# A change to a kernel

A Trainium2 kernel in raw Bass. Each change is traced through the code before it is run; then its result is given, and at the end why.

## The inputs

From the reference program:

~~~python
D_MODEL = 1024
BATCH = 1
SEQ = 512
DEPTH = 1
N_HEADS = 8
HEAD_DIM = 64
V_DIM = 2 * HEAD_DIM
QK_WIDTH = N_HEADS * 2 * HEAD_DIM
ATTN_WIDTH = N_HEADS * V_DIM
Q_BLOCK = 128
SSM_WIDTH = D_MODEL // 2
SSM_GROUP = 16
SSM_GROUPS = SSM_WIDTH // SSM_GROUP
SSM_STATE = 64
DT_MIN = 1e-3
DT_MAX = 1e-1
D_FF = 4 * D_MODEL
N_BUCKETS = 32
MAX_DISTANCE = 128
EPS = 1e-6
IN_WIDTH = 2 * QK_WIDTH + ATTN_WIDTH + SSM_WIDTH + 2 * D_MODEL
SPLITS = [QK_WIDTH, 2 * QK_WIDTH, 2 * QK_WIDTH + ATTN_WIDTH,
          2 * QK_WIDTH + ATTN_WIDTH + SSM_WIDTH,
          2 * QK_WIDTH + ATTN_WIDTH + SSM_WIDTH + D_MODEL]
kernel_name = 'hybrid_diffattn_s5_gated_block'
~~~

The reference program's inputs, by name, type and shape:

~~~text
x: float32 [1, 512, 1024]
g_mix: float32 [1, 1024]
w_in: float32 [1, 1024, 5632]
lambda_q1: float32 [1, 64]
lambda_k1: float32 [1, 64]
lambda_q2: float32 [1, 64]
lambda_k2: float32 [1, 64]
subln_g: float32 [1, 128]
rel_bias: float32 [32, 8]
ssm_a_re: float32 [1, 32, 64]
ssm_a_im: float32 [1, 32, 64]
ssm_log_dt: float32 [1, 32]
ssm_b_re: float32 [1, 32, 64, 16]
ssm_b_im: float32 [1, 32, 64, 16]
ssm_c_re: float32 [1, 32, 16, 64]
ssm_c_im: float32 [1, 32, 16, 64]
ssm_d: float32 [1, 512]
w_glu: float32 [1, 512, 2048]
w_out: float32 [1, 1024, 1024]
g_mlp: float32 [1, 1024]
w1: float32 [1, 1024, 4096]
w2: float32 [1, 4096, 1024]
g_final: float32 [1024]
~~~

## The kernel

This version passes the check below. Parts that the changes do not touch are left out, as marked.

~~~python
import math
from contextlib import ExitStack
import numpy as np
import concourse.bass as bass
from concourse import mybir
from concourse.alu_op_type import AluOpType as ALU
ACT = mybir.ActivationFunctionType
F32 = mybir.dt.float32
F32R = mybir.dt.float32r
P = 128
SEQ, D_MODEL = 512, 1024
N_HEADS, HEAD_DIM, V_DIM = 8, 64, 128
SSM_WIDTH, SSM_GROUP, SSM_GROUPS, SSM_STATE = 512, 16, 32, 64
D_FF = 4096
N_BUCKETS, MAX_DISTANCE = 32, 128
EPS = 1e-6
LAM_INIT = 0.8 - 0.6 * math.exp(-0.3 * 0)
MASKED = -1e30
TOK = SEQ // P
KT = D_MODEL // P
UT = SSM_WIDTH // P
PAIRS = SSM_GROUPS // 2
HALF = SEQ // 2
BIAS_W = 640
BLOCKS = N_HEADS * TOK
RING = 4
U_SSM, U_V, U_GA, U_QK, U_GS, U_GLU, U_OUT, U_MLP = 0, 4, 12, 20, 36, 44, 52, 60
N_UNITS = U_MLP + 64
COL_Q, COL_K, COL_V, COL_U, COL_GA, COL_GS = 0, 1024, 2048, 3072, 3584, 4608
B_SCORE, B_WT, B_O, B_QK, B_Y, B_BU, B_T = 0, 2, 3, 4, 5, 6, 4
def bucket_onehot():
    rel = SEQ - 1 - np.arange(BIAS_W)
    n = np.maximum(rel, 0)
    exact = N_BUCKETS // 2
    large = exact + (np.log(np.maximum(n, 1).astype(np.float32) / np.float32(exact)).astype(np.float32)
                     / np.float32(math.log(MAX_DISTANCE / exact)) * np.float32(N_BUCKETS - exact)).astype(np.int32)
    bucket = np.where(n < exact, n, np.minimum(large, N_BUCKETS - 1))
    return ((bucket[None, :] == np.arange(N_BUCKETS)[:, None]) & (rel >= 0)[None, :]).astype(np.float32)
def build(nc, x, g_mix, w_in, lambda_q1, lambda_k1, lambda_q2, lambda_k2, subln_g, rel_bias,
# ... lines 40 to 43 left out
    at = {"next": base}
    def sb(name, shape, dt=F32, offset=None):
        size = 4 * int(np.prod(shape[1:]))
        if offset is None:
            offset = at["next"]
            at["next"] += (size + 31) // 32 * 32
        at[name] = offset
        return nc.alloc_sbuf_tensor_at(name, list(shape), dt, offset=offset)
    def sem(name):
        return ctx.enter_context(nc.semaphore(name))
    ident = sb("ident", [P, P])
# ... lines 55 to 59 left out
    mixA = sb("mixA", [P, TOK, D_MODEL])
    V = sb("V", [P, TOK, D_MODEL])
    uT = sb("uT", [P, UT, SEQ])
    E_re = sb("E_re", [P, PAIRS, HALF])
    BT = sb("BT", [P, 2, 2, UT, P])
    CT = sb("CT", [P, PAIRS, 2, 2, 32])
# ... lines 66 to 77 left out
    cols = sb("cols", [P, 2 * KT + UT])
# ... lines 79 to 82 left out
    rstd = sb("rstd", [P, 3, TOK])
# ... lines 84 to 93 left out
    assert at["next"] <= nc.sbuf_usable_end, (at["next"], nc.sbuf_usable_end)
    pt = at["qT"]
    prm = sb("prm", [PAIRS, 20, P], offset=pt)
    b_nat = sb("b_nat", [P, 2, PAIRS, SSM_GROUP], offset=pt + 10240)
    c_nat = sb("c_nat", [P, 2, UT, 2, SSM_STATE], offset=pt + 12288)
    c_pk = sb("c_pk", [P, 2, PAIRS, SSM_GROUP], offset=pt + 16384)
    oneh = sb("oneh", [N_BUCKETS, BIAS_W], offset=pt + 18432)
    frow = sb("frow", [N_HEADS, BIAS_W], offset=pt + 20992)
    lamv = sb("lamv", [P, 2, 2, HEAD_DIM], offset=at["rt"] + 11264)
    cols_nat = sb("cols_nat", [2 * KT + UT, P], offset=pt + 23552)
    bb = sb("bb", [P, 2, PAIRS, 32], offset=at["rt"])
    bt = sb("bt", [P, 4, PAIRS, SSM_GROUP], offset=at["rt"] + 4096)
    rb = sb("rb", [N_BUCKETS, N_HEADS], offset=at["rt"] + 8192)
    dtt = sb("dtt", [PAIRS, 2, 2], offset=at["rt"] + 8256)
    em = sb("em", [P, 2, PAIRS, HALF // 2], offset=at["mixA"])
    scaled_ident = sb("scaled_ident", [P, TOK, P], offset=at["V"] + 8192)
    mixS = sb("mixS", [P, TOK, D_MODEL], offset=at["V"])
    gT_hi = sb("gT_hi", [P, UT, SEQ], F32R, offset=at["qT"])
    gT_lo = sb("gT_lo", [P, UT, SEQ], F32R, offset=at["bias"])
    zt = sb("zt", [P, 2, SEQ], offset=at["Pm"] + 4096)
    junk = sb("junk", [P, D_MODEL], offset=at["wT"])
    x2 = sb("x2", [P, TOK, D_MODEL], offset=at["E_im"])
    fT_hi = sb("fT_hi", [P, 2, KT, SEQ], F32R, offset=at["mixA"])
    fT_lo = sb("fT_lo", [P, 2, KT, SEQ], F32R, offset=at["mixA"] + 32768)
    fr = sb("fr", [P, 2, SEQ], offset=at["rt"])
    fs = sb("fs", [P, 2, SEQ], offset=at["rt"] + 4096)
    xg = sb("xg", [P, TOK, 512], offset=at["rt"])
    gfin = sb("gfin", [P, D_MODEL], offset=at["st"])
    assert at["fT_lo"] + 32768 <= at["E_im"]
    ps = ctx.enter_context(nc.psum_tensor("ps", [P, 8, 512], F32))
    g1_col, g2_col, d_col = cols[:, 0:KT], cols[:, KT:2 * KT], cols[:, 2 * KT:2 * KT + UT]
    frow_dram = nc.dram_tensor("frow_dram", [N_HEADS, P, BIAS_W], F32, kind="Internal").ap()
    x_in = [sem(f"x_in{t}") for t in range(TOK)]; cols_in = sem("cols_in"); x_again = sem("x_again"); out_stored = sem("out_stored")
    consts_in = sem("consts_in"); prm_in = sem("prm_in"); gfin_in = sem("gfin_in")
    frow_out = sem("frow_out"); frow_done = sem("frow_done"); frow_mm = sem("frow_mm")
    bias_in = [sem(f"bias_in{i}") for i in range(2)]
    raw_in = [sem(f"raw_in{i}") for i in range(RING)]
    w_hi_done = sem("w_hi_done"); w_lo_done = sem("w_lo_done"); unit_used = sem("unit_used")
    ident_set = sem("ident_set"); tiles_set = sem("tiles_set")
    x_squared = [sem(f"x_squared{t}") for t in range(TOK)]; x_sq = sem("x_sq"); ms_sum = sem("ms_sum"); scale_ready = sem("scale_ready"); x_rt = sem("x_rt"); x_rstd = sem("x_rstd"); scale_set = sem("scale_set")
    turned = sem("turned"); hT_hi_done = sem("hT_hi_done"); hT_lo_done = sem("hT_lo_done")
    u_copied = sem("u_copied")
    nat_ready = sem("nat_ready"); nat_copied = sem("nat_copied"); nat_added = sem("nat_added")
    gates_done = sem("gates_done"); zt_used = sem("zt_used")
    cols_turned = sem("cols_turned"); cols_copied = sem("cols_copied")
    prep = sem("prep"); lam_dots = sem("lam_dots"); args_ready = sem("args_ready"); prm_ready = sem("prm_ready"); prm_copied = sem("prm_copied"); prep_act = sem("prep_act"); prm_turned = sem("prm_turned")
    table = sem("table"); bb_ready = sem("bb_ready"); bb_turned = sem("bb_turned")
    BT_ready = sem("BT_ready"); c_turned = sem("c_turned"); c_packed = sem("c_packed")
    bu_ready = sem("bu_ready"); bu_read = sem("bu_read"); ssm_step = sem("ssm_step"); states_done = sem("states_done")
    y_ready = sem("y_ready"); y_done = sem("y_done"); gelu_done = sem("gelu_done")
    gT_hi_done = sem("gT_hi_done"); gT_lo_done = sem("gT_lo_done")
    qk_copied = sem("qk_copied")
    score_ready = sem("score_ready"); score_read = sem("score_read"); nmax_ready = sem("nmax_ready")
    exp_done = sem("exp_done"); att_step = sem("att_step"); wT_ready = sem("wT_ready")
    wT_copied = sem("wT_copied"); pv_done = sem("pv_done"); o_squared = sem("o_squared")
    o_gated = sem("o_gated"); rsub_step = sem("rsub_step"); mixed_done = sem("mixed_done")
    f_relu = sem("f_relu"); f_hi_done = sem("f_hi_done")
    f_sq = sem("f_sq"); f_lo_done = sem("f_lo_done"); out_ready = sem("out_ready"); gained = sem("gained")
    NAT_OUT, NAT_END = 2 * TOK, 12 * TOK
    block = ctx.enter_context(nc.Block())
    def col_unit(w, c0):
        return w[:, c0:c0 + P].rearrange("(k p) n -> p k n", p=P)
    def row_unit(w, r0, c0):
        return w[r0:r0 + 2 * P, c0:c0 + 512].rearrange("(k p) n -> p k n", p=P)
    def unit_source(u):
        if u < U_V:
            return col_unit(w_in, COL_U + P * u)
        if u < U_GA:
            return row_unit(w_in, 256 * ((u - U_V) % 4), COL_V + 512 * ((u - U_V) // 4))
        if u < U_QK:
            return row_unit(w_in, 256 * ((u - U_GA) % 4), COL_GA + 512 * ((u - U_GA) // 4))
        if u < U_GS:
            return col_unit(w_in, ((u - U_QK) % 2) * COL_K + P * ((u - U_QK) // 2))
# ... lines 167 to 178 left out
    MLP_ORDER = [("up", 0), ("up", 1), ("down", 0), ("up", 2), ("down", 1), ("up", 3), ("down", 2), ("down", 3)]
# ... lines 180 to 192 left out
    def gate_bank(c, t):
        return B_QK if c == 4 else t
    def turn_bank(g, k):
        return (B_T + k) % 8 if g == 0 else B_T + k % 4
    def wait_rows(eng, c, t):
        if t < TOK - 1:
            eng.wait_ge(nat_ready, (TOK - 1) * c + t + 1)
        else:
            eng.wait_ge(unit_used, last_unit(c) + 1)
    FIRST_D = 4
    def slot_parts(n):
        total = 3 * (PAIRS - FIRST_D)
        return [(FIRST_D + p // 3, p % 3) for p in range(total * n // BLOCKS, total * (n + 1) // BLOCKS)]
    def slot_units(n):
        h, i = n // TOK, n % TOK
        if i % 2 == 0 and h < N_HEADS - 1:
            return [U_QK + 2 * (h + 1) + i // 2 + 2]
        return {BLOCKS - 5: [U_GS + 2], BLOCKS - 1: [U_GS + 4, U_GS + 5]}.get(n, [])
    @block.sync
    def _(sp):
        for t in range(TOK):
            sp.dma_start(mixA[:, t, :], x[0, P * t:P * t + P, :]).then_inc(x_in[t], 16)
        def load_raw(u):
            if u >= RING:
                sp.wait_ge(w_lo_done, u - RING + 1)
            dst = raw[:, u % RING, :]
            src = unit_source(u)
            sp.dma_start(dst.rearrange("p (k n) -> p k n", k=src.shape[1]), src).then_inc(raw_in[u % RING], 16)
        def load_bias(h):
            if h >= 2:
                sp.wait_ge(score_read, 2 * TOK * (h - 1))
            else:
                sp.wait_ge(BT_ready, 4)
                sp.wait_ge(c_packed, 4)
                sp.wait_ge(table, 1)
                sp.wait_ge(frow_done, 16)
            src = bass.AP(frow_dram.tensor, h * P * BIAS_W + P - 1, [[BIAS_W - 1, P], [1, SEQ]])
            sp.dma_start(bias[:, h % 2, :], src).then_inc(bias_in[h % 2], 16)
        for u in range(RING):
            load_raw(u)
        for src, dst in ((ssm_log_dt[0].rearrange("(i two) -> i two", two=2), dtt[:, 0, :]),
                         (ssm_a_re[0].rearrange("(i two) s -> i (two s)", two=2), prm[:, 0, :]),
                         (ssm_a_im[0].rearrange("(i two) s -> i (two s)", two=2), prm[:, 1, :])):
            sp.dma_start(dst, src).then_inc(prm_in, 16)
        for src, dst in ((bass.AP(subln_g.tensor, 0, [[0, P], [1, V_DIM]]), gsub[:, :]),
                         (bass.AP(lambda_q1.tensor, 0, [[0, P], [1, HEAD_DIM]]), lamv[:, 0, 0, :]),
                         (bass.AP(lambda_k1.tensor, 0, [[0, P], [1, HEAD_DIM]]), lamv[:, 0, 1, :]),
                         (bass.AP(lambda_q2.tensor, 0, [[0, P], [1, HEAD_DIM]]), lamv[:, 1, 0, :]),
                         (bass.AP(lambda_k2.tensor, 0, [[0, P], [1, HEAD_DIM]]), lamv[:, 1, 1, :]),
                         (rel_bias, rb[:, :]), (onehot, oneh[:, :]),
                         (ssm_b_re[0].rearrange("(i two) s h -> (two s) i h", two=2), b_nat[:, 0, :, :]),
                         (ssm_b_im[0].rearrange("(i two) s h -> (two s) i h", two=2), b_nat[:, 1, :, :]),
                         (ssm_c_re[0].rearrange("(t g) h s -> (g h) t s", g=8), c_nat[:, 0, :, 0, :]),
                         (ssm_c_re[0].rearrange("(t g) h s -> (g h) t s", g=8), c_nat[:, 0, :, 1, :]),
                         (ssm_c_im[0].rearrange("(t g) h s -> (g h) t s", g=8), c_nat[:, 1, :, 0, :]),
                         (ssm_c_im[0].rearrange("(t g) h s -> (g h) t s", g=8), c_nat[:, 1, :, 1, :])):
            sp.dma_start(dst, src).then_inc(consts_in, 16)
        for u in range(RING, N_UNITS):
            load_raw(u)
            if u == U_GA + 4:
                load_bias(0)
                load_bias(1)
            if U_QK + 6 <= u < U_QK + 6 + 2 * (N_HEADS - 2) and u % 2 == 0:
                load_bias((u - U_QK - 6) // 2 + 2)
            if u == U_OUT:
                sp.wait_ge(y_done, UT)
                for t in range(TOK):
                    sp.dma_start(x2[:, t, :], x[0, P * t:P * t + P, :]).then_inc(x_again, 16)
                sp.dma_start(gfin[:, :], bass.AP(g_final.tensor, 0, [[0, P], [1, D_MODEL]])).then_inc(gfin_in, 16)
        for t in range(TOK):
            sp.wait_ge(out_ready, 2 * t + 2)
            sp.dma_start(out[0, P * t:P * t + P, :], x2[:, t, :]).then_inc(out_stored, 16)
        sp.wait_ge(out_stored, 16 * TOK)
    N_PRM, N_CONST, N_COLS = 3, 13, 3
    STEPS = 12
    def add_states(i, eng, add):
        eng.wait_ge(ssm_step, STEPS * i + 11)
        add(st[:, 0, :], rt[:, 0, :], rt[:, 2, :], ALU.subtract).then_inc(states_done, 1)
        eng.wait_ge(ssm_step, STEPS * i + 12)
        add(st[:, 1, :], st[:, 1, :], rt[:, 3, :], ALU.add).then_inc(states_done, 1)
    @block.gpsimd
    def _(pool):
        nc.gpsimd.memset(ident[:, :], 0.0).then_inc(ident_set, 1)
        nc.gpsimd.memset(eps_t[:, :], EPS).then_inc(tiles_set, 1)
        nc.gpsimd.memset(halfpi[:, :], math.pi / 2).then_inc(tiles_set, 1)
        pool.wait_ge(ident_set, 1)
        nc.gpsimd.affine_select(out=ident[:, :], in_=ident[:, :], compare_op=ALU.not_equal, fill=1.0,
                                base=0, pattern=[[-1, P]], channel_multiplier=1).then_inc(ident_set, 1)
        nc.gpsimd.memset(bb[:, :, :, :], 0.0).then_inc(tiles_set, 1)
        nc.gpsimd.memset(CT[:, :, :, :, :], 0.0).then_inc(tiles_set, 1)
        nc.gpsimd.memset(E_re[:, :, 0:1], 1.0).then_inc(tiles_set, 1)
        nc.gpsimd.memset(E_im[:, :, 0:1], 0.0).then_inc(tiles_set, 1)
        def split_lo(u):
            pool.wait_ge(w_hi_done, u + 1)
            nc.gpsimd.tensor_tensor(w_lo[:, u % RING, :], raw[:, u % RING, :],
                                    w_hi[:, u % RING, :].bitcast(F32), ALU.subtract).then_inc(w_lo_done, 1)
        for u in range(U_QK + 4):
            split_lo(u)
        for n in range(BLOCKS):
            for u in slot_units(n):
                split_lo(u)
            for i, part in slot_parts(n):
                if part == 2 and i < PAIRS - 1:
                    add_states(i, pool, nc.gpsimd.tensor_tensor)
            if n == BLOCKS - 5:
                split_lo(U_GS + 3)
        for u in range(U_GS + 6, N_UNITS):
            split_lo(u)
    @block.scalar
    def _(act):
        def col(src):
            return src.rearrange("(k p) -> k p", p=P)
        for src, dst in ((col(g_mix[0]), cols_nat[0:KT, :]), (col(g_mlp[0]), cols_nat[KT:2 * KT, :]),
                         (col(ssm_d[0]), cols_nat[2 * KT:, :])):
            act.dma_start(dst, src).then_inc(cols_in, 16)
        act.wait_ge(tiles_set, 2)
        nc.scalar.activation(osq[:, 0:1], eps_t[:, :], ACT.Sqrt)
        for t in range(TOK):
            if t % 2 == 0:
                act.wait_ge(x_in[t], 16)
                nc.scalar.activation(V[:, 0, :], mixA[:, t, :], ACT.Square,
                                     accum_out=ms[:, 0, 0, t:t + 1]).then_inc(x_squared[t], 1)
            act.wait_ge(x_squared[t], 1)
            nc.scalar.activation(ms[:, 0, 1, t:t + 1], ms[:, 0, 0, t:t + 1], ACT.Sqrt, bias=eps_t[:, :],
                                 scale=1.0 / D_MODEL).then_inc(x_rt, 1)
        def split_hi(u):
            if u >= N_UNITS:
                return
            act.wait_ge(raw_in[u % RING], 16 * (u // RING + 1))
            if u >= RING:
                act.wait_ge(unit_used, u - RING + 1)
            nc.scalar.activation(w_hi[:, u % RING, :], raw[:, u % RING, :], ACT.Identity).then_inc(w_hi_done, 1)
        def turn_hi(g, k, gain):
            act.wait_ge(turned, KT * g + k + 1)
            kw = {} if gain is None else {"scale": gain[:, k:k + 1]}
            nc.scalar.activation(hT_hi[:, k, :], ps[:, turn_bank(g, k), :], ACT.Identity, **kw).then_inc(hT_hi_done, 1)
        act.wait_ge(cols_turned, 1)
        nc.scalar.activation(cols[:, :], ps[:, 0, 0:2 * KT + UT], ACT.Identity).then_inc(cols_copied, 1)
        split_hi(0)
        act.wait_ge(cols_copied, 1)
        for k in range(KT):
            turn_hi(0, k, g1_col)
            if k == 2:
                split_hi(1)
        for u in range(U_SSM, U_V):
            split_hi(u + 2)
            if u == 0:
                act.wait_ge(prm_in, 16 * N_PRM)
                nc.scalar.activation(dtt[:, 1, :], dtt[:, 0, :], ACT.Exp).then_inc(prep_act, 1)
                act.wait_ge(args_ready, 1)
                nc.scalar.activation(prm[:, 4, :], prm[:, 2, :], ACT.Exp).then_inc(prep_act, 1)
                act.wait_ge(lam_dots, 2)
                nc.scalar.activation(nlam[:, 2:4], nlam[:, 0:2], ACT.Exp).then_inc(prep_act, 1)
            if u == 1:
                act.wait_ge(args_ready, 3)
                nc.scalar.activation(prm[:, 6, :], prm[:, 8, :], ACT.Sin).then_inc(prep_act, 1)
                nc.scalar.activation(prm[:, 5, :], prm[:, 9, :], ACT.Sin, bias=halfpi[0:PAIRS, :],
                                     scale=-1.0).then_inc(prep_act, 1)
            act.wait_ge(unit_used, U_SSM + u + 1)
            nc.scalar.activation(uT[:, u, :], ps[:, 4 + u, :], ACT.Identity).then_inc(u_copied, 1)
        act.wait_ge(frow_out, 2)
        act.dma_start(frow_dram, frow[:, :].unsqueeze(1).to_broadcast([N_HEADS, P, BIAS_W])).then_inc(frow_done, 16)
        def copy_c():
            for ri in range(2):
                act.wait_ge(c_turned, ri + 1)
                for g2 in range(2):
                    rows = slice(64 * g2, 64 * g2 + 64)
                    src = ps[rows, 4 + ri, :].rearrange("p (t j g h) -> p (t j) g h", t=UT, g=2, h=SSM_GROUP)
                    nc.scalar.activation(c_pk[rows, ri, :, :], src[:, :, g2, :], ACT.Identity).then_inc(c_packed, 1)
        def copy_bb(half):
            for n in (2 * half, 2 * half + 1):
                act.wait_ge(bb_turned, n + 1)
                nc.scalar.activation(BT[:, n // 2, n % 2, :, :].rearrange("p t s -> p (t s)"),
                                     ps[:, 6 + n % 2, :], ACT.Identity).then_inc(BT_ready, 1)
        for u in range(U_V, U_QK):
            split_hi(u + 2)
# ... lines 369 to 374 left out
            if last:
                for t in range(TOK):
                    wait_rows(act, c, t)
                    if c < 2:
                        nc.scalar.activation(V[:, t, 512 * c:512 * c + 512], ps[:, t, :],
                                             ACT.Identity).then_inc(nat_copied, 1)
                    else:
                        if c == 2:
                            act.wait_ge(table, 1)
                        nc.scalar.activation(mixA[:, t, 512 * (c - 2):512 * (c - 1)], ps[:, t, :], ACT.Tanh,
                                             scale=0.5).then_inc(nat_copied, 1)
        def copy_qk(v):
            act.wait_ge(unit_used, U_QK + v + 1)
            h = v // 2
            if h >= 2:
                act.wait_ge(score_ready, TOK * (h - 1))
            if v == 0:
                act.wait_ge(table, 1)
                act.wait_ge(frow_done, 16)
            dst = (qT, kT)[v % 2][:, h % 2, :]
            nc.scalar.activation(dst, ps[:, B_QK, :], ACT.Identity,
                                 scale=(HEAD_DIM ** -0.5 if v % 2 == 0 else 1.0)).then_inc(qk_copied, 1)
        def exps(n):
            L = P * (n % TOK + 1)
            act.wait_ge(nmax_ready, n + 1)
            for m in range(2):
                nc.scalar.activation(Pm[:, n % 2, m, 0:L], Pm[:, n % 2, m, 0:L], ACT.Exp,
                                     bias=nmx[:, n % 2, m:m + 1],
                                     accum_out=sums[:, n % 2, m:m + 1]).then_inc(exp_done, 1)
        def copy_wT(n):
            L = P * (n % TOK + 1)
            act.wait_ge(wT_ready, n + 1)
            if n >= 2:
                act.wait_ge(pv_done, n - 1)
            nc.scalar.activation(wT[:, n % 2, 0:L], ps[:, B_WT, 0:L], ACT.Identity).then_inc(wT_copied, 1)
        def square_o(h):
            act.wait_ge(pv_done, TOK * (h + 1))
            for i in range(TOK):
                n = TOK * h + i
                if n >= 1:
                    act.wait_ge(o_squared, n)
                nc.scalar.activation(osq[:, :], ps[:, B_O, P * i:P * i + P], ACT.Square,
                                     scale=rinv[:, n % 8, 0:1],
                                     accum_out=ssq[:, i, h:h + 1]).then_inc(o_squared, 1)
        def gate_tanh(c, t):
            wait_rows(act, c, t)
            nc.scalar.activation(mixS[:, t, 512 * (c - 4):512 * (c - 3)], ps[:, gate_bank(c, t), :], ACT.Tanh,
                                 scale=0.5).then_inc(nat_copied, 1)
        for v in range(2):
            split_hi(U_QK + v + 2)
# ... lines 425 to 442 left out
        nc.scalar.activation(ssq[:, :, :], ssq[:, :, :], ACT.Sqrt, bias=eps_t[:, :],
                             scale=1.0 / V_DIM).then_inc(rsub_step, 1)
        for u in range(U_GS + 4, U_GLU):
            split_hi(u + 2)
            if u == U_GS + 4:
# ... lines 448 to 450 left out
                for k in range(UT):
                    act.wait_ge(gelu_done, k + 1)
                    nc.scalar.activation(gT_hi[:, k, :], uT[:, k, :], ACT.Identity).then_inc(gT_hi_done, 1)
        for t in range(TOK):
            gate_tanh(5, t)
        for u in range(U_GLU, U_OUT):
# ... lines 457 to 461 left out
            if (u - U_GLU) % 4 == 1:
                for t in range(TOK):
                    n = TOK * ((c - 6) // 2) + t
                    wait_rows(act, c, t)
                    if n >= 2:
                        act.wait_ge(zt_used, n - 1)
                    nc.scalar.activation(zt[:, n % 2, :], ps[:, t, :], ACT.Tanh, scale=0.5).then_inc(nat_copied, 1)
        for u in range(U_OUT, U_MLP):
            split_hi(u + 2)
# ... lines 471 to 478 left out
        def half_stats(g, half, t, count, before):
            act.wait_ge(nat_added, count)
            if before:
                act.wait_ge(x_sq, before)
            nc.scalar.activation(junk[:, 0:512], x2[:, t, 512 * half:512 * half + 512], ACT.Square,
                                 accum_out=ms[:, g, half, t:t + 1]).then_inc(x_sq, 1)
        f = 0
        for step, (kind, quarter) in enumerate(MLP_ORDER):
            for n in range(8):
                u = U_MLP + 8 * step + n
                split_hi(u + 2)
                if kind == "up":
                    act.wait_ge(unit_used, u + 1)
                    if f >= 2:
                        act.wait_ge(f_sq, f - 1)
                        act.wait_ge(f_hi_done, f - 1)
                    nc.scalar.activation(fr[:, f % 2, :], ps[:, B_T + f % 4, :], ACT.Relu).then_inc(f_relu, 1)
# ... lines 496 to 498 left out
                    nc.scalar.activation(fT_hi[:, quarter % 2, n, :], fr[:, f % 2, :],
                                         ACT.Square).then_inc(f_hi_done, 1)
                    f += 1
                    if quarter == 0 and n >= 4:
# ... lines 503 to 505 left out
                        if t == 3:
                            act.wait_ge(x_sq, 2 * TOK)
                            act.wait_ge(ms_sum, 1)
                            nc.scalar.activation(ms[:, 1, 1, :], ms[:, 1, 1, :], ACT.Identity, bias=eps_t[:, :],
                                                 scale=1.0 / D_MODEL).then_inc(x_rt, 1)
        for t in range(TOK):
            half_stats(2, 0, t, NAT_END - TOK, 2 * TOK + t)
        act.wait_ge(x_sq, 3 * TOK)
        nc.scalar.activation(ms[:, 2, 0, :], ms[:, 2, 0, :], ACT.Identity, bias=eps_t[:, :],
                             scale=1.0 / D_MODEL).then_inc(x_rt, 1)
        nc.scalar.activation(osq[:, 0:1], eps_t[:, :], ACT.Sqrt)
        def scale_out(t):
            act.wait_ge(x_rstd, TOK + t + 1)
            act.wait_ge(gained, t + 1)
            nc.scalar.activation(x2[:, t, 0:512], x2[:, t, 0:512], ACT.Identity,
                                 scale=rstd[:, 2, t:t + 1]).then_inc(out_ready, 1)
        for t in range(TOK):
            half_stats(2, 1, t, NAT_END - TOK + t + 1, 3 * TOK + t)
            if t:
                scale_out(t - 1)
            act.wait_ge(x_sq, 3 * TOK + t + 1)
            act.wait_ge(x_rt, TOK + 2)
            nc.scalar.activation(ms[:, 2, 1, t:t + 1], ms[:, 2, 1, t:t + 1], ACT.Sqrt,
                                 bias=ms[:, 2, 0, t:t + 1], scale=1.0 / D_MODEL).then_inc(x_rt, 1)
        scale_out(TOK - 1)
    @block.vector
    def _(dve):
        steps = [0]
        def link(ins):
            steps[0] += 1
            ins.then_inc(prep, 1)
        def settle():
            dve.wait_ge(prep, steps[0])
        TT, TS, STT = nc.vector.tensor_tensor, nc.vector.tensor_scalar, nc.vector.scalar_tensor_tensor
        def turn_lo(g, k, gain):
            dve.wait_ge(hT_hi_done, KT * g + k + 1)
            src, hi = ps[:, turn_bank(g, k), :], hT_hi[:, k, :].bitcast(F32)
            if gain is None:
                ins = TT(hT_lo[:, k, :], src, hi, ALU.subtract)
            else:
                ins = STT(out=hT_lo[:, k, :], in0=src, scalar=gain[:, k:k + 1], in1=hi,
                          op0=ALU.mult, op1=ALU.subtract)
            ins.then_inc(hT_lo_done, 1)
        for t in range(1, TOK, 2):
            dve.wait_ge(x_in[t], 16)
            if t > 1:
                dve.wait_ge(x_squared[t - 2], 1)
            nc.vector.tensor_tensor_reduce(out=V[:, 1, :], in0=mixA[:, t, :], in1=mixA[:, t, :], scale=1.0,
                                           scalar=0.0, op0=ALU.mult, op1=ALU.add,
                                           accum_out=ms[:, 0, 0, t:t + 1]).then_inc(x_squared[t], 1)
        dve.wait_ge(ident_set, 2)
        for t in range(TOK):
            dve.wait_ge(x_rt, t + 1)
            nc.vector.reciprocal(rstd[:, 0, t:t + 1], ms[:, 0, 1, t:t + 1]).then_inc(x_rstd, 1)
            dve.wait_ge(x_rstd, t + 1)
            TS(scaled_ident[:, t, :], ident[:, :], rstd[:, 0, t:t + 1], None, ALU.mult).then_inc(scale_set, 1)
        dve.wait_ge(cols_copied, 1)
        for k in range(KT):
            turn_lo(0, k, g1_col)
        def prow(i):
            return prm[:, i, :]
        A_RE, A_IM, A_DT, TH, MAG, COS, SIN, TURNS, RED, ABS, LR, LI, DEN, T0, T1, CR, CI = range(17)
        dt_b = dtt[:, 1, :].unsqueeze(2).to_broadcast([PAIRS, 2, SSM_STATE])
        def by_group(i):
            return prow(i).rearrange("i (two s) -> i two s", two=2)
        dve.wait_ge(prep_act, 1)
        TT(by_group(A_DT), by_group(A_RE), dt_b, ALU.mult).then_inc(args_ready, 1)
        link(TT(by_group(TH), by_group(A_IM), dt_b, ALU.mult))
        settle()
        dve.wait_ge(consts_in, 16 * N_CONST)
        for j in range(2):
# ... lines 577 to 582 left out
        BIG = 1.5 * 2.0 ** 23
# ... lines 584 to 595 left out
        settle()
        TS(prow(RED), prow(RED), 3.1415925, -3.1415925, ALU.min, ALU.max).then_inc(args_ready, 1)
        dve.wait_ge(args_ready, 2)
        STT(out=prow(ABS), in0=prow(RED), scalar=-1.0, in1=prow(RED), op0=ALU.mult,
# ... lines 600 to 626 left out
        dve.wait_ge(prm_turned, 1)
        nc.vector.tensor_copy(mag[:, :, :].rearrange("p a i -> p (a i)"), ps[:, 4, 0:5 * PAIRS]).then_inc(prm_copied, 1)
        dve.wait_ge(prm_copied, 1)
        dve.wait_ge(frow_mm, 1)
        TS(frow[:, 0:512], ps[0:N_HEADS, 5, :], 1.0, None, ALU.mult).then_inc(frow_out, 1)
        TS(frow[:, 512:BIAS_W], ps[0:N_HEADS, 6, 0:BIAS_W - 512], 0.0, MASKED, ALU.mult, ALU.add).then_inc(frow_out, 1)
        link(TT(nlam[:, 0:1], nlam[:, 3:4], nlam[:, 2:3], ALU.subtract))
        settle()
# ... lines 635 to 656 left out
        dve.wait_ge(tiles_set, 6)
        dve.wait_ge(turned, KT)
        levels = HALF.bit_length() - 1
        for lv in range(levels):
# ... lines 661 to 710 left out
        def halves(ap):
            return ap.rearrange("p (c j) -> p c j", c=2)
        def ssm_part(i, part):
            def done(k):
                dve.wait_ge(ssm_step, STEPS * i + k)
            er = E_re[:, i:i + 1, :].to_broadcast([P, 2, HALF])
# ... lines 717 to 748 left out
        def y_skip(ut):
            dve.wait_ge(y_ready, 4 * ut + 4)
            STT(out=uT[:, ut, :], in0=uT[:, ut, :], scalar=d_col[:, ut:ut + 1], in1=ps[:, B_Y, :],
                op0=ALU.mult, op1=ALU.add).then_inc(y_done, 1)
        def gate_a(c):
            for t in range(TOK):
                dve.wait_ge(nat_copied, TOK * (2 + c) + t + 1)
                g = mixA[:, t, 512 * c:512 * c + 512].rearrange("p (h v) -> p h v", v=V_DIM)
                STT(out=g, in0=g, scalar=1.0, in1=gsub[:, :].unsqueeze(1).to_broadcast([P, 4, V_DIM]),
                    op0=ALU.add, op1=ALU.mult).then_inc(gates_done, 1)
# ... lines 759 to 764 left out
        def pre(n):
            h, i = n // TOK, n % TOK
            L = P * (i + 1)
# ... lines 768 to 776 left out
            dve.wait_ge(score_read, 2 * n + 2)
            TS(nmx[:, n % 2, :], mx[:, n % 2, :], -1.0, None, ALU.mult).then_inc(nmax_ready, 1)
        def post(n):
            L = P * (n % TOK + 1)
            dve.wait_ge(exp_done, 2 * n + 2)
            nc.vector.reciprocal(rinv[:, n % 8, :], sums[:, n % 2, :]).then_inc(att_step, 1)
            dve.wait_ge(att_step, 3 * n + 1)
            STT(out=cfac[:, n % 2, :], in0=rinv[:, n % 8, 1:2], scalar=sums[:, n % 2, 0:1], in1=nlam[:, 0:1],
                op0=ALU.mult, op1=ALU.mult).then_inc(att_step, 1)
            dve.wait_ge(att_step, 3 * n + 2)
            STT(out=Pm[:, n % 2, 0, 0:L], in0=Pm[:, n % 2, 1, 0:L], scalar=cfac[:, n % 2, :],
                in1=Pm[:, n % 2, 0, 0:L], op0=ALU.mult, op1=ALU.add).then_inc(att_step, 1)
        def gate_o(h):
            dve.wait_ge(o_squared, TOK * (h + 1))
            for i in range(TOK):
                n = TOK * h + i
                g = mixA[:, i, V_DIM * h:V_DIM * h + V_DIM]
                STT(out=g, in0=ps[:, B_O, P * i:P * i + P], scalar=rinv[:, n % 8, 0:1], in1=g,
                    op0=ALU.mult, op1=ALU.mult).then_inc(o_gated, 1)
# ... lines 796 to 809 left out
        def gate_s(c):
            for t in range(TOK):
                dve.wait_ge(nat_copied, TOK * (4 + c) + t + 1)
                g = mixS[:, t, 512 * c:512 * c + 512]
                TS(g, g, 0.25, 0.25, ALU.mult, ALU.add).then_inc(gates_done, 1)
        y_skip(UT - 1)
        gate_s(0)
# ... lines 817 to 820 left out
        for half in range(2):
# ... lines 822 to 831 left out
            else:
                dve.wait_ge(rsub_step, 1)
                nc.vector.reciprocal(rsub[:, :, :], ssq[:, :, :]).then_inc(rsub_step, 1)
            for t in range(TOK):
                wait_rows(dve, (7 + 2 * half), t)
                dve.wait_ge(zt_used, TOK * half + t + 1)
                TT(mixS[:, t, cols], ps[:, t, :], mixS[:, t, cols], ALU.mult).then_inc(nat_added, 1)
            dve.wait_ge(rsub_step, 2)
            dve.wait_ge(o_gated, BLOCKS)
            for t in range(TOK):
                dve.wait_ge(nat_added, TOK * half + t + 1)
                for h in range(4 * half, 4 * half + 4):
                    hc = slice(V_DIM * h, V_DIM * h + V_DIM)
# ... lines 845 to 849 left out
        def add_chunk(c, index):
            for t in range(TOK):
                add_rows(c, index, t)
        def add_rows(c, index, t):
            wait_rows(dve, c, t)
            if index > 3:
                dve.wait_ge(nat_added, TOK * (index - 2) + t + 1)
            cols = slice(512 * (c % 2), 512 * (c % 2) + 512)
            if c < 12:
                ins = TT(x2[:, t, cols], x2[:, t, cols], ps[:, t, :], ALU.add)
            else:
                ins = STT(out=x2[:, t, cols], in0=ps[:, t, :], scalar=rstd2[:, t:t + 1], in1=x2[:, t, cols],
                          op0=ALU.mult, op1=ALU.add)
            ins.then_inc(nat_added, 1)
        add_chunk(10, 2)
        for k in range(0, 4):
# ... lines 866 to 870 left out
        for kind, quarter in MLP_ORDER:
            if kind == "up":
                for n in range(8):
                    dve.wait_ge(f_relu, f + 1)
                    if f >= 2:
                        dve.wait_ge(f_lo_done, f - 1)
                    TT(fs[:, f % 2, :], fr[:, f % 2, :], fr[:, f % 2, :], ALU.mult).then_inc(f_sq, 1)
                    dve.wait_ge(f_sq, f + 1)
                    dve.wait_ge(f_hi_done, f + 1)
                    TT(fT_lo[:, quarter % 2, n, :], fs[:, f % 2, :], fT_hi[:, quarter % 2, n, :].bitcast(F32),
                       ALU.subtract).then_inc(f_lo_done, 1)
                    f += 1
                if quarter == 0:
                    dve.wait_ge(x_sq, 2 * TOK)
                    TT(ms[:, 1, 1, :], ms[:, 1, 0, :], ms[:, 1, 1, :], ALU.add).then_inc(ms_sum, 1)
                    dve.wait_ge(x_rt, TOK + 1)
                    nc.vector.reciprocal(rstd2[:, :], ms[:, 1, 1, :]).then_inc(scale_ready, 1)
                    dve.wait_ge(scale_ready, 1)
            else:
                for half in range(2):
                    if (quarter, half) != (3, 1):
                        add_chunk(12 + 2 * quarter + half, 4 + 2 * quarter + half)
        dve.wait_ge(gfin_in, 16)
        dve.wait_ge(x_sq, 3 * TOK)
        for t in range(TOK):
            dve.wait_ge(nat_added, NAT_END - TOK)
            TT(x2[:, t, 0:512], x2[:, t, 0:512], gfin[:, 0:512], ALU.mult).then_inc(gained, 1)
        def norm_out(t):
            dve.wait_ge(x_rt, TOK + 2 + t + 1)
            nc.vector.reciprocal(rstd[:, 2, t:t + 1], ms[:, 2, 1, t:t + 1]).then_inc(x_rstd, 1)
            dve.wait_ge(x_rstd, TOK + t + 1)
            dve.wait_ge(gained, TOK + t + 1)
            TS(x2[:, t, 512:1024], xg[:, t, :], rstd[:, 2, t:t + 1], None, ALU.mult).then_inc(out_ready, 1)
        for t in range(TOK):
            add_rows(19, 11, t)
            dve.wait_ge(nat_added, NAT_END - TOK + t + 1)
            TT(xg[:, t, :], x2[:, t, 512:1024], gfin[:, 512:1024], ALU.mult).then_inc(gained, 1)
            if t:
                norm_out(t - 1)
        norm_out(TOK - 1)
    @block.tensor
    def _(pe):
        def mm3(dst, a_hi, a_lo, b_hi, b_lo, start, stop):
            nc.tensor.matmul(dst, a_hi, b_hi, start=start, stop=False)
            nc.tensor.matmul(dst, a_hi, b_lo, start=False, stop=False)
            return nc.tensor.matmul(dst, a_lo, b_hi, start=False, stop=stop)
        mlp_first = U_MLP
        def col_mm(u, bank, ks):
            for k in ks:
                if u == U_SSM:
                    pe.wait_ge(hT_lo_done, k + 1)
                elif u == mlp_first:
                    pe.wait_ge(hT_lo_done, 2 * KT + k + 1)
                c = slice(P * k, P * k + P)
                mm = mm3(ps[:, bank, :], w_hi[:, u % RING, c], w_lo[:, u % RING, c],
                         hT_hi[:, k, :], hT_lo[:, k, :], k == 0, k == KT - 1)
            return mm
# ... lines 928 to 943 left out
        def unit_done(mm):
            mm.then_inc(unit_used, 1)
        COPIED = {0: 0, 1: 1, 2: 2, 3: 3, 4: 4, 5: 5, 6: 6, 8: 7}
        ADDED = {7: 0, 9: 1}
        ADDED.update({c: c - 8 for c in range(10, 20)})
        def nat_free(c, t):
            if c == 0:
                pe.wait_ge(hT_lo_done, KT)
            elif c == 4:
                if t == 0:
# ... lines 954 to 965 left out
            else:
                pe.wait_ge(nat_added, TOK * ADDED[c - 1] + t + 1)
        def turn(g, ks, src, ready, count):
            pe.wait_ge(ready, count)
            for k in ks:
                if k >= 4:
                    pe.wait_ge(hT_lo_done, KT * g + k - 3)
                elif g == 1:
                    pe.wait_ge(qk_copied, 2 * N_HEADS)
                    pe.wait_ge(nat_copied, 5 * TOK)
                    pe.wait_ge(y_done, UT)
                elif g == 2:
                    pe.wait_ge(hT_lo_done, 2 * KT)
                for t in range(TOK):
                    mm = nc.tensor.transpose(ps[:, turn_bank(g, k), P * t:P * t + P], src[:, t, P * k:P * k + P],
                                             ident[:, :])
                mm.then_inc(turned, 1)
        def drive(i):
            j, ut = i % 4, i // 4
            rows = slice(32 * j, 32 * j + 32)
            pe.wait_ge(BT_ready, 4)
            pe.wait_ge(u_copied, ut + 1)
            if i:
                pe.wait_ge(ssm_step, STEPS * (i - 1) + 4)
            for c in range(2):
                for ri in range(2):
                    mm = nc.tensor.matmul(ps[:, B_BU + ri, HALF * c:HALF * c + HALF], BT[rows, c, ri, ut, :],
                                          uT[rows, ut, HALF * c:HALF * c + HALF], start=True, stop=True)
            mm.then_inc(bu_ready, 1)
        def readout(i):
            j, ut = i % 4, i // 4
            pe.wait_ge(states_done, 2 * i + 2)
            if j == 0 and ut:
                pe.wait_ge(y_done, ut)
            if i == 0:
                pe.wait_ge(table, 1)
            for c in range(2):
                for ri in range(2):
                    mm = nc.tensor.matmul(ps[32 * j:32 * j + 32, B_Y, HALF * c:HALF * c + HALF],
                                          CT[:, i, c, ri, :], st[:, ri, HALF * c:HALF * c + HALF],
                                          start=(ri == 0), stop=(ri == 1), tile_position=(0, 32 * j))
            mm.then_inc(y_ready, 1)
        pe.wait_ge(ident_set, 2)
        pe.wait_ge(cols_in, 16 * N_COLS)
        nc.tensor.transpose(ps[:, 0, 0:2 * KT + UT], cols_nat[:, :],
                            ident[0:2 * KT + UT, 0:2 * KT + UT]).then_inc(cols_turned, 1)
        for t in range(TOK):
            pe.wait_ge(scale_set, t + 1)
            for k in range(KT):
                if t == 0 and k == 4:
                    pe.wait_ge(cols_copied, 1)
                mm = nc.tensor.matmul(ps[:, turn_bank(0, k), P * t:P * t + P], mixA[:, t, P * k:P * k + P],
                                      scaled_ident[:, t, :], start=True, stop=True)
                if t == TOK - 1:
                    mm.then_inc(turned, 1)
        for u in range(U_SSM, U_V):
            pe.wait_ge(w_lo_done, u + 1)
            unit_done(col_mm(u, 4 + u, range(KT)))
        pe.wait_ge(prm_ready, 1)
        pe.wait_ge(u_copied, 1)
        for n, row in enumerate((4, 5, 6, 15, 16)):
            mm = nc.tensor.transpose(ps[:, 4, PAIRS * n:PAIRS * n + PAIRS], prm[:, row, :],
                                     ident[0:PAIRS, 0:PAIRS])
        mm.then_inc(prm_turned, 1)
        pe.wait_ge(consts_in, 16 * N_CONST)
        pe.wait_ge(u_copied, 3)
        nc.tensor.matmul(ps[0:N_HEADS, 5, :], rb[:, :], oneh[:, 0:512], start=True, stop=True)
        nc.tensor.matmul(ps[0:N_HEADS, 6, 0:BIAS_W - 512], rb[:, :], oneh[:, 512:BIAS_W], start=True,
                         stop=True).then_inc(frow_mm, 1)
        def turn_c():
            for ri in range(2):
                pe.wait_ge((prm_copied, frow_out)[ri], ri + 1)
                for ut in range(UT):
                    mm = nc.tensor.transpose(ps[:, 4 + ri, P * ut:P * ut + P],
                                             c_nat[:, ri, ut, :, :].rearrange("p a s -> p (a s)"), ident[:, :])
                mm.then_inc(c_turned, 1)
        def turn_bb(half):
            for ri in range(2):
# ... lines 1044 to 1046 left out
                else:
                    pe.wait_ge(frow_out, 2)
                    pe.wait_ge(u_copied, UT)
                for ut in range(UT):
                    mm = nc.tensor.transpose(ps[:, 6 + ri, P * ut:P * ut + P],
# ... lines 1052 to 1070 left out
        def qk_part(v, part):
            u = U_QK + v
            if part == 0:
                pe.wait_ge(w_lo_done, u + 1)
                if v:
                    pe.wait_ge(qk_copied, v)
                else:
                    pe.wait_ge(c_packed, 4)
            mm = col_mm(u, B_QK, range(4 * part, 4 * part + 4))
            if part:
                unit_done(mm)
# ... lines 1082 to 1084 left out
        def scores(n):
            h, i = n // TOK, n % TOK
            L = P * (i + 1)
# ... lines 1088 to 1097 left out
        def turn_w(n):
            pe.wait_ge(att_step, 3 * n + 3)
            if n:
                pe.wait_ge(wT_copied, n)
            for j in range(n % TOK + 1):
                mm = nc.tensor.transpose(ps[:, B_WT, P * j:P * j + P], Pm[:, n % 2, 0, P * j:P * j + P],
                                         ident[:, :])
            mm.then_inc(wT_ready, 1)
        def pv(n):
            h, i = n // TOK, n % TOK
            pe.wait_ge(wT_copied, n + 1)
            if i == 0 and h:
                pe.wait_ge(o_gated, TOK * h)
            for j in range(i + 1):
                mm = nc.tensor.matmul(ps[:, B_O, P * i:P * i + P], wT[:, n % 2, P * j:P * j + P],
                                      V[:, j, V_DIM * h:V_DIM * h + V_DIM], start=(j == 0), stop=(j == i))
            mm.then_inc(pv_done, 1)
# ... lines 1115 to 1128 left out
        def fill_ssm(n):
            for i, part in slot_parts(n):
                if part == 0 and i + 1 < PAIRS:
                    drive(i + 1)
                if part == 2:
                    readout(i)
# ... lines 1135 to 1167 left out
        for step, (kind, quarter) in enumerate(MLP_ORDER):
            for n in range(8):
                u = U_MLP + 8 * step + n
                if kind == "up":
                    pe.wait_ge(w_lo_done, u + 1)
                    if f < 4:
                        pe.wait_ge(hT_lo_done, 2 * KT + 4 + f + 1)
                    else:
                        pe.wait_ge(f_relu, f - 3)
# ... lines 1177 to 1183 left out
_INS = ['x', 'g_mix', 'w_in', 'lambda_q1', 'lambda_k1', 'lambda_q2', 'lambda_k2', 'subln_g', 'rel_bias',
        'ssm_a_re', 'ssm_a_im', 'ssm_log_dt', 'ssm_b_re', 'ssm_b_im', 'ssm_c_re', 'ssm_c_im', 'ssm_d',
        'w_glu', 'w_out', 'g_mlp', 'w1', 'w2', 'g_final']
def kernel(**inputs):
# ... lines 1188 to 1193 left out
    for name, a in given.items():
        arrays[f"in_{name}"] = a
        ap = nc.dram_tensor(f"in_{name}", a.shape, mybir.dt.from_np(a.dtype), kind="ExternalInput").ap()
        args.append(ap[0] if name in ("w_in", "w_glu", "w_out", "w1", "w2") else ap)
    out = nc.dram_tensor("out", (1, SEQ, D_MODEL), F32, kind="ExternalOutput").ap()
# ... lines 1199 to 1202 left out
~~~

## The check

Each version is built for the chip and then run in the instruction-level simulator with its race detector on. The run must end, and the outputs must be finite and agree with the reference within bounds. A version can fail by a data race, a semaphore race, a deadlock, NaN or inf, wrong values, a read of memory that it has not written, or a refusal by the build. The simulator fills memory that was never written with NaN and refuses most reads of bytes that still belong to an earlier tile.

## Change 1, to the kernel above

~~~diff
--- before.py
+++ after.py
@@ -106,7 +106,6 @@
     rb = sb("rb", [N_BUCKETS, N_HEADS], offset=at["rt"] + 8192)
     dtt = sb("dtt", [PAIRS, 2, 2], offset=at["rt"] + 8256)
     em = sb("em", [P, 2, PAIRS, HALF // 2], offset=at["mixA"])
-    scaled_ident = sb("scaled_ident", [P, TOK, P], offset=at["V"] + 8192)
     mixS = sb("mixS", [P, TOK, D_MODEL], offset=at["V"])
     gT_hi = sb("gT_hi", [P, UT, SEQ], F32R, offset=at["qT"])
     gT_lo = sb("gT_lo", [P, UT, SEQ], F32R, offset=at["bias"])
@@ -130,7 +129,7 @@
     raw_in = [sem(f"raw_in{i}") for i in range(RING)]
     w_hi_done = sem("w_hi_done"); w_lo_done = sem("w_lo_done"); unit_used = sem("unit_used")
     ident_set = sem("ident_set"); tiles_set = sem("tiles_set")
-    x_squared = [sem(f"x_squared{t}") for t in range(TOK)]; x_sq = sem("x_sq"); ms_sum = sem("ms_sum"); scale_ready = sem("scale_ready"); x_rt = sem("x_rt"); x_rstd = sem("x_rstd"); scale_set = sem("scale_set")
+    x_squared = [sem(f"x_squared{t}") for t in range(TOK)]; x_sq = sem("x_sq"); ms_sum = sem("ms_sum"); scale_ready = sem("scale_ready"); x_rt = sem("x_rt"); x_rstd = sem("x_rstd"); x_scaled = sem("x_scaled")
     turned = sem("turned"); hT_hi_done = sem("hT_hi_done"); hT_lo_done = sem("hT_lo_done")
     u_copied = sem("u_copied")
     nat_ready = sem("nat_ready"); nat_copied = sem("nat_copied"); nat_added = sem("nat_added")
@@ -148,7 +147,7 @@
     wT_copied = sem("wT_copied"); pv_done = sem("pv_done"); o_squared = sem("o_squared")
     o_gated = sem("o_gated"); rsub_step = sem("rsub_step"); mixed_done = sem("mixed_done")
     f_relu = sem("f_relu"); f_hi_done = sem("f_hi_done")
-    f_sq = sem("f_sq"); f_lo_done = sem("f_lo_done"); out_ready = sem("out_ready"); gained = sem("gained")
+    f_sq = sem("f_sq"); f_lo_done = sem("f_lo_done"); out_ready = sem("out_ready"); gained = sem("gained"); rows_gained = sem("rows_gained"); last_gained = sem("last_gained"); out_ready_hi = sem("out_ready_hi")
     NAT_OUT, NAT_END = 2 * TOK, 12 * TOK
     block = ctx.enter_context(nc.Block())
     def col_unit(w, c0):
@@ -260,7 +259,8 @@
                     sp.dma_start(x2[:, t, :], x[0, P * t:P * t + P, :]).then_inc(x_again, 16)
                 sp.dma_start(gfin[:, :], bass.AP(g_final.tensor, 0, [[0, P], [1, D_MODEL]])).then_inc(gfin_in, 16)
         for t in range(TOK):
-            sp.wait_ge(out_ready, 2 * t + 2)
+            sp.wait_ge(out_ready, t + 1)
+            sp.wait_ge(out_ready_hi, t + 1)
             sp.dma_start(out[0, P * t:P * t + P, :], x2[:, t, :]).then_inc(out_stored, 16)
         sp.wait_ge(out_stored, 16 * TOK)
     N_PRM, N_CONST, N_COLS = 3, 13, 3
@@ -270,6 +270,9 @@
         add(st[:, 0, :], rt[:, 0, :], rt[:, 2, :], ALU.subtract).then_inc(states_done, 1)
         eng.wait_ge(ssm_step, STEPS * i + 12)
         add(st[:, 1, :], st[:, 1, :], rt[:, 3, :], ALU.add).then_inc(states_done, 1)
+    def gain_rows(eng, mult, t, done):
+        eng.wait_ge(nat_added, NAT_END - TOK + t + 1)
+        mult(xg[:, t, :], x2[:, t, 512:1024], gfin[:, 512:1024], ALU.mult).then_inc(done, 1)
     @block.gpsimd
     def _(pool):
         nc.gpsimd.memset(ident[:, :], 0.0).then_inc(ident_set, 1)
@@ -298,6 +301,9 @@
                 split_lo(U_GS + 3)
         for u in range(U_GS + 6, N_UNITS):
             split_lo(u)
+        pool.wait_ge(gfin_in, 16)
+        for t in range(TOK - 1):
+            gain_rows(pool, nc.gpsimd.tensor_tensor, t, rows_gained)
     @block.scalar
     def _(act):
         def col(src):
@@ -310,8 +316,11 @@
         for t in range(TOK):
             if t % 2 == 0:
                 act.wait_ge(x_in[t], 16)
-                nc.scalar.activation(V[:, 0, :], mixA[:, t, :], ACT.Square,
+                nc.scalar.activation(V[:, t, :], mixA[:, t, :], ACT.Square,
                                      accum_out=ms[:, 0, 0, t:t + 1]).then_inc(x_squared[t], 1)
+            if t == 2:
+                act.wait_ge(cols_turned, 1)
+                nc.scalar.activation(cols[:, :], ps[:, 0, 0:2 * KT + UT], ACT.Identity).then_inc(cols_copied, 1)
             act.wait_ge(x_squared[t], 1)
             nc.scalar.activation(ms[:, 0, 1, t:t + 1], ms[:, 0, 0, t:t + 1], ACT.Sqrt, bias=eps_t[:, :],
                                  scale=1.0 / D_MODEL).then_inc(x_rt, 1)
@@ -326,8 +335,6 @@
             act.wait_ge(turned, KT * g + k + 1)
             kw = {} if gain is None else {"scale": gain[:, k:k + 1]}
             nc.scalar.activation(hT_hi[:, k, :], ps[:, turn_bank(g, k), :], ACT.Identity, **kw).then_inc(hT_hi_done, 1)
-        act.wait_ge(cols_turned, 1)
-        nc.scalar.activation(cols[:, :], ps[:, 0, 0:2 * KT + UT], ACT.Identity).then_inc(cols_copied, 1)
         split_hi(0)
         act.wait_ge(cols_copied, 1)
         for k in range(KT):
@@ -546,19 +553,22 @@
                 ins = STT(out=hT_lo[:, k, :], in0=src, scalar=gain[:, k:k + 1], in1=hi,
                           op0=ALU.mult, op1=ALU.subtract)
             ins.then_inc(hT_lo_done, 1)
-        for t in range(1, TOK, 2):
+        def x_square(t):
             dve.wait_ge(x_in[t], 16)
-            if t > 1:
-                dve.wait_ge(x_squared[t - 2], 1)
-            nc.vector.tensor_tensor_reduce(out=V[:, 1, :], in0=mixA[:, t, :], in1=mixA[:, t, :], scale=1.0,
+            nc.vector.tensor_tensor_reduce(out=V[:, t, :], in0=mixA[:, t, :], in1=mixA[:, t, :], scale=1.0,
                                            scalar=0.0, op0=ALU.mult, op1=ALU.add,
                                            accum_out=ms[:, 0, 0, t:t + 1]).then_inc(x_squared[t], 1)
-        dve.wait_ge(ident_set, 2)
-        for t in range(TOK):
+        def x_scale(t):
             dve.wait_ge(x_rt, t + 1)
             nc.vector.reciprocal(rstd[:, 0, t:t + 1], ms[:, 0, 1, t:t + 1]).then_inc(x_rstd, 1)
             dve.wait_ge(x_rstd, t + 1)
-            TS(scaled_ident[:, t, :], ident[:, :], rstd[:, 0, t:t + 1], None, ALU.mult).then_inc(scale_set, 1)
+            TS(mixA[:, t, :], mixA[:, t, :], rstd[:, 0, t:t + 1], None, ALU.mult).then_inc(x_scaled, 1)
+        x_square(1)
+        x_scale(0)
+        x_scale(1)
+        x_square(3)
+        x_scale(2)
+        x_scale(3)
         dve.wait_ge(cols_copied, 1)
         for k in range(KT):
             turn_lo(0, k, g1_col)
@@ -899,12 +909,15 @@
             dve.wait_ge(x_rt, TOK + 2 + t + 1)
             nc.vector.reciprocal(rstd[:, 2, t:t + 1], ms[:, 2, 1, t:t + 1]).then_inc(x_rstd, 1)
             dve.wait_ge(x_rstd, TOK + t + 1)
-            dve.wait_ge(gained, TOK + t + 1)
-            TS(x2[:, t, 512:1024], xg[:, t, :], rstd[:, 2, t:t + 1], None, ALU.mult).then_inc(out_ready, 1)
+            if t < TOK - 1:
+                dve.wait_ge(rows_gained, t + 1)
+            else:
+                dve.wait_ge(last_gained, 1)
+            TS(x2[:, t, 512:1024], xg[:, t, :], rstd[:, 2, t:t + 1], None, ALU.mult).then_inc(out_ready_hi, 1)
         for t in range(TOK):
             add_rows(19, 11, t)
-            dve.wait_ge(nat_added, NAT_END - TOK + t + 1)
-            TT(xg[:, t, :], x2[:, t, 512:1024], gfin[:, 512:1024], ALU.mult).then_inc(gained, 1)
+            if t == TOK - 1:
+                gain_rows(dve, TT, t, last_gained)
             if t:
                 norm_out(t - 1)
         norm_out(TOK - 1)
@@ -1010,12 +1023,12 @@
         nc.tensor.transpose(ps[:, 0, 0:2 * KT + UT], cols_nat[:, :],
                             ident[0:2 * KT + UT, 0:2 * KT + UT]).then_inc(cols_turned, 1)
         for t in range(TOK):
-            pe.wait_ge(scale_set, t + 1)
+            pe.wait_ge(x_scaled, t + 1)
             for k in range(KT):
                 if t == 0 and k == 4:
                     pe.wait_ge(cols_copied, 1)
-                mm = nc.tensor.matmul(ps[:, turn_bank(0, k), P * t:P * t + P], mixA[:, t, P * k:P * k + P],
-                                      scaled_ident[:, t, :], start=True, stop=True)
+                mm = nc.tensor.transpose(ps[:, turn_bank(0, k), P * t:P * t + P], mixA[:, t, P * k:P * k + P],
+                                         ident[:, :])
                 if t == TOK - 1:
                     mm.then_inc(turned, 1)
         for u in range(U_SSM, U_V):
~~~

### Trace

1. Hunks in order.
   - `scaled_ident` (2048 bytes at V+8192) goes.
   - Semaphore `scale_set` becomes `x_scaled`; `rows_gained`, `last_gained` and `out_ready_hi` are new.
   - SP waits `out_ready` at t+1 and `out_ready_hi` at t+1.
   - New helper `gain_rows` reads x2 and gfin and writes xg.
   - Pool runs it for t = 0..2 after its last `split_lo`.
   - ACT squares now dump into `V[:, t, :]`, and the cols copy out of bank 0 moves into the t == 2 trip.
   - DVE squares dump into `V[:, t, :]`, `wait_ge(ident_set, 2)` goes, and mixA is scaled in place in the order sq1, sc0, sc1, sq3, sc2, sc3.
   - `norm_out` takes new waits and a new increment.
   - PE turns mixA with `transpose` against `ident`.

2. Names and space. No printed line still uses `scaled_ident` or `scale_set`. The removed tensor had an explicit offset, so `at["next"]` does not move. The printed list comes to about 88 semaphores, three more than before, against the 256 on the core, of which some are reserved.

3. V as dump. Rows are 4096 bytes. ACT writes rows 0 and 2, DVE rows 1 and 3, so no two dumps share bytes. That explains the removed `x_squared[t - 2]` wait, which guarded a reuse of row 1. The next writer is ACT's `V[:, t, 512 * c:...]` copy. ACT has by then passed `x_squared[1]` and `x_squared[3]` in its own loop, and its own squares through `x_squared[0]` and `[2]`. Both dump writers are ordered before the copy.

4. In-place scaling. Could `TS(mixA[:, t, :], ...)` overwrite rows still being squared, or rows not loaded yet?
   - t=0: `x_in[0]` → ACT square → `x_squared[0]` → ACT sqrt → `x_rt` 1 → DVE `wait_ge(x_rt, 1)` → reciprocal, `x_rstd` 1 → scale.
   - t=1: the DVE square increments `x_squared[1]`; ACT waits on it and gives `x_rt` 2; DVE waits 2.
   - t=2 and t=3 repeat this with `x_rt` 3 and 4.
   
   Each square completes and each load lands before the overwrite. The reciprocal result is also guarded by an explicit `x_rstd` wait, which the Trainium skill's VectorE page calls for: its drain does not make a [P,1] scalar safe for the next operation.

5. Does the interleaving cycle? On DVE, sc0 and sc1 need `x_rt` 1 and 2; ACT needs only `x_squared[0]` and sq1 for those. Then sq3 needs only its load. ACT at t=2 squares, then waits `cols_turned`. PE produces that after `ident_set` 2 and `cols_in` 48, before its first `x_scaled` wait. Pool sets ident without waiting on anyone else. The cols loads are issued by ACT ahead of the loop. ACT then copies cols and gives `x_rt` 3; sq3 releases its t=3 sqrt. PE may sit at `cols_copied` with t=0, k=4, but neither ACT nor DVE waits on PE in this stretch except for the already issued cols turn. The order closes with no cycle.

6. Bank 0. `turn_bank(0, k)` is 4,5,6,7,0,1,2,3. While ACT reads bank 0, PE can write only banks 4 to 7, since k=4 waits `cols_copied`. The PSUM page's bank-and-quadrant collision therefore has no pair here. Later, `turn_hi` waits `turned` k+1, incremented only in the t=3 trip, after all of PE's writes to that bank; MATMULs complete in program order. `turn_lo` follows `hT_hi_done`.

7. The transpose itself. Output, data and `ident` are all fp32, the same operand form as `turn`. Four 128-column pieces fill a bank, with nothing accumulating, so clearing bits does no harm. PE's own `ident_set` 2 wait covers ident. DVE no longer reads ident in the printed code; its removed wait had protected the `scaled_ident` read, and the tables still wait `tiles_set` 6. The value is x·rstd moved exactly, then multiplied by `g1_col` as before.

8. Does anyone need unscaled mixA afterwards? `em` and the tanh gates overwrite it. The residual comes from a fresh load, `sp.dma_start(x2[:, t, :], x[0, ...])`. The table code comes after `dve.wait_ge(turned, KT)`, so `em` cannot overtake PE's reads. The raw x is not missed.

9. Tail counts. `nat_added` is 44 after index 10; `add_rows(19, 11, t)` brings it to 45, 46, 47, 48. Pool waits 45, 46, 47 and DVE's last call waits 48. Only DVE increments it, so each value names one row. Pool gives `rows_gained` 1, 2, 3; `norm_out(0..2)` waits 1, 2, 3, and `norm_out(3)` waits `last_gained` 1. `gained` keeps its first four increments, which are all that `scale_out` asks for.

10. Pool's operands. x2, xg and gfin are all SBUF, the right side for an engine without PSUM access, and all [128, 512] fp32. gfin is guarded by Pool's own `wait_ge(gfin_in, 16)`, the full count of its one DMA. xg occupies rt to rt+8192, exactly over `fr` and `fs`. Can Pool overwrite a live `fr` or `fs`? ACT's last Square of `fr` increments `f_hi_done`, on which DVE waits before its last `fT_lo`. DVE's last reads of `fr` and `fs` precede its chunk 19 adds on a strict FIFO, and Pool starts only after the first add of chunk 19 has completed. The PE waits between are partly in left-out lines, but the DVE chain alone covers both buffers.

11. Overwriting x2's high half. `norm_out(t)` writes `x2[:, t, 512:1024]`, which Pool and ACT both read. Pool's read is over at `rows_gained` t+1. ACT's Square is over because its sqrt waits `x_sq` 12+t+1 before `x_rt` 7+t, on which `norm_out` waits. For t=3 the multiply is on DVE and `last_gained` orders xg. All readers finish first.

12. Progress at the tail, t=2. DVE adds row 2 (47), then `norm_out(1)` wants `x_rt` 8, `x_rstd` 6 and `rows_gained` 2. Pool needs only 46 for that, already given at t=1. ACT gave `x_rt` 8 in its t=1 trip; its `scale_out(0)` before that needs `x_rstd` 5 from `norm_out(0)`, issued in DVE's t=1 trip. At t=3, 48 is incremented just ahead of DVE's wait. Pool's last `split_lo` cannot block on this tail, because chunk 19's data depends on that unit having been split.

13. Output. `out_ready` is now only ACT's, 1 to 4, and `out_ready_hi` only DVE's, 1 to 4. SP waits for both at t+1, then stores row t. No mixture of the two engines' increments can satisfy either wait early, and totals reach 4 each.

14. Weighing. No fault was found. The riskiest new access is Pool's write of `xg[:, t, :]` over `fr`/`fs` and its read of x2; `eng.wait_ge(nat_added, NAT_END - TOK + t + 1)` closes its start, and `dve.wait_ge(rows_gained, t + 1)` closes its end. The in-place scaling of mixA is closed by `dve.wait_ge(x_rt, t + 1)`. The forecast is that the version passes.

Verdict before the run: it passes the check (chance of passing: 93 in 100).

### Result

The version passed the check.

## Why change 1 passed

A near version failed with a data race:

~~~text
RaceCondition: Single-core race (core 0)
READ(xg_112) without proper synchronization with prior op WRITE(xg_112) which is Pool instruction #162, but this READ is only synchronized with Pool instructions through #161.
Prior Instruction I-733 :  PL TensorTensor wait:S[nat_added]>=47 out=[dt.float32@xg_112_set+1024:[[2048, 128], [1, 512]]] in=[dt.float32@x2_107_set+2560:[[4096, 128], [1, 512]], dt.float32@gfin_113_set+512:[[1024, 128], [1, 512]]] op=AluOpType.mult  update:S[rows_gained]++1
[cut]
~~~

From that version to this one:

~~~diff
--- before.py
+++ after.py
@@ -148,5 +148,5 @@
     o_gated = sem("o_gated"); rsub_step = sem("rsub_step"); mixed_done = sem("mixed_done")
     f_relu = sem("f_relu"); f_hi_done = sem("f_hi_done")
-    f_sq = sem("f_sq"); f_lo_done = sem("f_lo_done"); out_ready = sem("out_ready"); gained = sem("gained"); rows_gained = sem("rows_gained"); out_ready_hi = sem("out_ready_hi")
+    f_sq = sem("f_sq"); f_lo_done = sem("f_lo_done"); out_ready = sem("out_ready"); gained = sem("gained"); rows_gained = sem("rows_gained"); last_gained = sem("last_gained"); out_ready_hi = sem("out_ready_hi")
     NAT_OUT, NAT_END = 2 * TOK, 12 * TOK
     block = ctx.enter_context(nc.Block())
@@ -271,7 +271,7 @@
         eng.wait_ge(ssm_step, STEPS * i + 12)
         add(st[:, 1, :], st[:, 1, :], rt[:, 3, :], ALU.add).then_inc(states_done, 1)
-    def gain_rows(eng, mult, t):
+    def gain_rows(eng, mult, t, done):
         eng.wait_ge(nat_added, NAT_END - TOK + t + 1)
-        mult(xg[:, t, :], x2[:, t, 512:1024], gfin[:, 512:1024], ALU.mult).then_inc(rows_gained, 1)
+        mult(xg[:, t, :], x2[:, t, 512:1024], gfin[:, 512:1024], ALU.mult).then_inc(done, 1)
     @block.gpsimd
     def _(pool):
@@ -304,5 +304,5 @@
         pool.wait_ge(gfin_in, 16)
         for t in range(TOK - 1):
-            gain_rows(pool, nc.gpsimd.tensor_tensor, t)
+            gain_rows(pool, nc.gpsimd.tensor_tensor, t, rows_gained)
     @block.scalar
     def _(act):
@@ -910,10 +910,13 @@
             nc.vector.reciprocal(rstd[:, 2, t:t + 1], ms[:, 2, 1, t:t + 1]).then_inc(x_rstd, 1)
             dve.wait_ge(x_rstd, TOK + t + 1)
-            dve.wait_ge(rows_gained, t + 1)
+            if t < TOK - 1:
+                dve.wait_ge(rows_gained, t + 1)
+            else:
+                dve.wait_ge(last_gained, 1)
             TS(x2[:, t, 512:1024], xg[:, t, :], rstd[:, 2, t:t + 1], None, ALU.mult).then_inc(out_ready_hi, 1)
         for t in range(TOK):
             add_rows(19, 11, t)
             if t == TOK - 1:
-                gain_rows(dve, TT, t)
+                gain_rows(dve, TT, t, last_gained)
             if t:
                 norm_out(t - 1)
~~~

The change splits the last gain multiply between two engines: Pool forms `xg` rows 0 to 2, DVE forms row 3. The place most easily broken is the proof that Pool's row 2 is finished before `norm_out(2)` reads it.

In this version Pool alone increments `rows_gained`, to 1, 2, 3, and `dve.wait_ge(rows_gained, t + 1)` asks for 1, 2, 3. DVE's own row has `last_gained`, so the value 3 can only mean that all three Pool rows are done.

The near version put both engines on `rows_gained`. On DVE at t=3, `gain_rows(dve, TT, t)` is issued before `norm_out(2)`, and its increment could supply the third count while Pool's row 2 was still running. The message shows this: the prior write is Pool's TensorTensor with `wait:S[nat_added]>=47` at `xg_112_set+1024`, which is row 2 (2 × 512), and the read is synchronized only through Pool #161, one instruction earlier. The reader is cut from the message; likely it is the `TS` of `norm_out(2)`.

The rule, that a counter fed by two unordered engines does not say whose work is finished where either engine's increment could supply the missing count, follows from the code's counts and the message.

The trace in hindsight. Step 9 decided it: `rows_gained` 1, 2, 3 from Pool alone, `last_gained` 1 from DVE. Recounted, `nat_added` is 44 before chunk 19 and 45 to 48 in it; `x_rt` 8 and `x_rstd` 5 and 6 in step 12 also hold. Step 13 applies the same one-engine test to `out_ready` and `out_ready_hi`.



Step 10 named left-out PE lines but did not rest on them; step 12's claim about chunk 19's data leans on them. Step 3 leaned on the printed ACT loop only. The pass settles, for the simulator, the `fr`/`fs` overlap and the in-place scaling of `mixA`. It settles nothing about the chip.

To carry over. When a loop's work is split between two engines, check for each wait whether the other engine's increment, issued earlier than the wait, could supply the missing count; here a separate semaphore for the row left on DVE made the count unambiguous.
